# A change to a kernel

A Trainium2 kernel in raw Bass. Each change is traced through the code before it is run; then its result is given, and at the end why.

## The inputs

From the reference program:

~~~python
D_MODEL = 1024
BATCH = 1
SEQ = 1024
DEPTH = 2
N_EVEN = (DEPTH + 1) // 2
N_ODD = DEPTH // 2
HEAD_DIM = 64
ATTN_HEADS = D_MODEL // (2 * HEAD_DIM)
ATTN_KV_HEADS = max(1, ATTN_HEADS // 4)
WINDOW = 128
ATTN_BLOCK = 128
SSM_D_INNER = D_MODEL // 2
SSM_HEAD_DIM = 64
SSM_HEADS = SSM_D_INNER // SSM_HEAD_DIM
SSM_GROUPS = 2
SSM_D_STATE = 128
SSM_CONV = 4
SSM_CHUNK = 128
SSM_CONV_CH = SSM_D_INNER + 2 * SSM_GROUPS * SSM_D_STATE
Q_COLS = ATTN_HEADS * HEAD_DIM
KV_COLS = ATTN_KV_HEADS * HEAD_DIM
MIX_WIDTH = Q_COLS + SSM_D_INNER
IN_COLS = Q_COLS + 2 * KV_COLS + SSM_D_INNER + SSM_CONV_CH + SSM_HEADS
CONV_CH = D_MODEL
CONV_KERNEL = 31
MOE_GROUPS = 4
MOE_EXPERTS_PER_GROUP = 8
MOE_EXPERTS = MOE_GROUPS * MOE_EXPERTS_PER_GROUP
MOE_TOP_K = 2
EXPERT_FF = D_MODEL // 2
MOE_BLOCK = 128
RMS_EPS = 1e-6
LN_EPS = 1e-5
kernel_name = 'hybrid_swa_ssd_conformer_hmoe'
~~~

The reference program's inputs, by name, type and shape:

~~~text
x: float32 [1, 1024, 1024]
mix_norm_g: float32 [1, 1024]
w_in: float32 [1, 1024, 2312]
q_norm_g: float32 [1, 64]
k_norm_g: float32 [1, 64]
attn_sinks: float32 [1, 8]
ssm_conv_w: float32 [1, 4, 1024]
ssm_conv_b: float32 [1, 1024]
ssm_dt_bias: float32 [1, 8]
ssm_a_log: float32 [1, 8]
ssm_d: float32 [1, 8]
ssm_out_norm_g: float32 [1, 512]
w_out: float32 [1, 1024, 1024]
conv_norm_g: float32 [1, 1024]
conv_w_pw1: float32 [1, 1024, 2048]
conv_b_pw1: float32 [1, 2048]
conv_w_dw: float32 [1, 31, 1024]
conv_b_dw: float32 [1, 1024]
conv_ln_g: float32 [1, 1024]
conv_ln_b: float32 [1, 1024]
conv_w_pw2: float32 [1, 1024, 1024]
conv_b_pw2: float32 [1, 1024]
moe_norm_g: float32 [2, 1024]
moe_w_group: float32 [2, 1024, 4]
moe_b_group: float32 [2, 4]
moe_w_expert: float32 [2, 1024, 32]
moe_b_expert: float32 [2, 4, 8]
moe_w_gate_up: float32 [2, 32, 1024, 1024]
moe_w_down: float32 [2, 32, 512, 1024]
~~~

## The kernel

This version passes the check below. Parts that the changes do not touch are left out, as marked.

~~~python
from contextlib import ExitStack
import math
import numpy as np
import concourse.bass as bass
import concourse.mybir as mybir
from concourse.alu_op_type import AluOpType as ALU
F32 = mybir.dt.float32
I32 = mybir.dt.int32
BF16 = mybir.dt.bfloat16
ACT = mybir.ActivationFunctionType
AX = mybir.AxisListType
P = 128
D = 1024
T = 1024
NT = T // P
KD = D // P
DH = 64
NH = 8
NKV = 2
NS = 8
DI = 512
# ... lines 22 to 38 left out
TB = 32
# ... lines 40 to 53 left out
class Link:
    def __init__(self, eng, sem, per=None):
        self.eng, self.sem, self.per, self.base, self.n = eng, sem, per, 0, 0
    def begin(self, turn):
        if self.per is not None and self.n:
            assert self.n == self.per, (self.n, self.per)
        self.base, self.n = turn * self.per, 0
    def __call__(self, ins):
        self.n += 1
        ins.then_inc(self.sem, 1)
        self.eng.wait_ge(self.sem, self.base + self.n)
G_IN, CONV_B, CONV_W, G_SSM, G_QK, ROWS = 0, 1, 2, 6, 7, 8
def at(i, n=1):
    return bass.ds(i, n)
def wait(eng, sem, value):
    if not (isinstance(value, int) and value <= 0):
# ... lines 70 to 87 left out
class Trunk:
    def __init__(self, nc, ins, out):
        self.nc, self.i, self.out = nc, ins, out
    def build(self):
        nc = self.nc
        with ExitStack() as ctx:
            self.ctx = ctx
            sb = lambda name, shape, dt=F32: ctx.enter_context(nc.sbuf_tensor(name, shape, dt))
            self.x = sb("x_res", [P, NT, D])
            self.ident = sb("ident", [P, P])
            self.upper = sb("upper", [P, P])
            self.ones = sb("ones", [P, P])
            self.mhalf = sb("mhalf", [P, 16])
            self.ps = ctx.enter_context(nc.psum_tensor("ps", [P, 8, 512], F32))
            self.rows_loaded = ctx.enter_context(nc.semaphore("rows_loaded"))
# ... lines 103 to 108 stand in the diff
            self.dma_sems = [{n: ctx.enter_context(nc.semaphore(f"{n}_{layer}")) for n in (
                "table_made", "gathered0", "gathered1", "gathered2", "stored0", "stored1", "stored2", "stored3", "stored4", "stored5",
                "over_gathered", "over_stored", "gu_loaded0", "wd_loaded0")} for layer in range(2)]
            self.w_router = [sb("w_router", [P, KD, NR])] * 2
            self.b_router = [sb("b_router", [P, NR])] * 2
            self.g_moe = [sb("g_moe", [P, KD])] * 2
            self.g_exp = [sb("g_exp", [P, KD])] * 2
            self.m_ss, self.m_rstd = sb("m_ss", [P, NT]), sb("m_rstd", [P, NT])
# ... lines 117 to 140 left out
def load_router(k, sp, n):
    I = k.i
    with k.nc.allow_non_contiguous_dma(reason="router weights and a gain by channel"):
        sp.dma_start(k.w_router[n][:, :, 0:NG], I["moe_w_group"][n].rearrange("(k p) n -> p k n", p=P)).then_inc(k.router_loaded, 16)
        sp.dma_start(k.w_router[n][:, :, NG:NR], I["moe_w_expert"][n].rearrange("(k p) n -> p k n", p=P)).then_inc(k.router_loaded, 16)
        sp.dma_start(k.g_moe[n][:], I["moe_norm_g"][n].rearrange("(k p) -> p k", p=P)).then_inc(k.router_loaded, 16)
        sp.dma_start(k.g_exp[n][:], I["moe_norm_g"][n].rearrange("(p k) -> p k", k=KD)).then_inc(k.router_loaded, 16)
        sp.dma_start(k.b_router[n][:, 0:NG], I["moe_b_group"][n].partition_broadcast(P)).then_inc(k.router_loaded, 16)
        sp.dma_start(k.b_router[n][:, NG:NR], I["moe_b_expert"][n].rearrange("g e -> (g e)").partition_broadcast(P)).then_inc(k.router_loaded, 16)
def mixer(k):
    nc, x, ident, upper, ones, mhalf, ps = k.nc, k.x, k.ident, k.upper, k.ones, k.mhalf, k.ps
    I = k.i
    with ExitStack() as ctx:
        sb = lambda name, shape, dt=F32: ctx.enter_context(nc.sbuf_tensor(name, shape, dt))
        sem = semaphores(nc, ctx)
# ... lines 156 to 161 left out
        dt_bias = sb("dt_bias", [P, NS])
        a_coef = sb("a_coef", [P, NS])
        d_skip = sb("d_skip", [P, NS])
# ... lines 165 to 168 left out
        xT = sb("m_xT", [P, KD, P])
# ... lines 170 to 175 left out
        kd = sb("kd", [P, NKV, 2, DH])
# ... lines 177 to 188 left out
        esink = sb("esink", [P, 2, 4])
        den = sb("den", [P, 2, 4])
        rden = sb("rden", [P, 2, 4])
        pT = s[:, :, :, :].rearrange("p g j k -> p g (j k)").rearrange("p g (s j q) -> p g s j q", s=2, j=4)
        t_dt = sb("t_dt", [P, 4, NS])
        dt = sb("dt", [P, 2, NS])
        a = sb("a", [P, NS])
        acum = sb("acum", [P, NS])
# ... lines 197 to 202 stand in the diff
        xde = sb("xde", [P, NS, DH])
        xskip = sb("xskip", [P, DI])
        btm = sb("btm", [P, 2 * P])
        state = sb("state", [P, NS, DH])
        y = sb("y", [P, NS, DH])
        y2 = y[:, :, :].rearrange("p h d -> p (h d)")
        sq_q, sq_k = y2, kd[:, 0, :, :].rearrange("p a d -> p (a d)")
        y_ss = sb("y_ss", [P, 1])
        y_r = sb("y_r", [P, 1])
        ycat = sb("ycat", [P, D])
        yT = sb("m_yT", [P, KD, P])
        attn_T = (yT[:, 0:4, :], ycat[:, 0:DI].rearrange("p (k t) -> p k t", k=4))
        x0_loaded, x1_loaded, x_loaded, small_loaded = sem("x0_loaded"), sem("x1_loaded"), sem("x_loaded"), sem("small_loaded")
        wq_loaded, wkv_loaded, wz_loaded, wx_loaded = [sem("wq0_loaded"), sem("wq1_loaded")], sem("wkv_loaded"), sem("wz_loaded"), [sem("wx0_loaded"), sem("wx1_loaded")]
        par_loaded, xT_loaded, xT_scaled = sem("m_par_loaded"), sem("m_xT_loaded"), sem("m_xT_scaled")
        rstd_turned, rstd_stored, rstd_spread = sem("rstd_turned"), sem("rstd_stored"), sem("rstd_spread")
        wo_loaded = sem("wo_loaded")
        consts, ident_ready, act_consts = sem("consts"), sem("ident_ready"), sem("act_consts")
# ... lines 221 to 227 stand in the diff
        pv_out, y_out, yT_ready, x_added = sem("pv_out"), sem("y_out"), sem("yT_ready"), sem("x_added")
        qk_squared, qk_summed, qk_rstd, qk_normed = sem("qk_squared"), sem("qk_summed"), sem("qk_rstd"), sem("qk_normed")
# ... lines 230 to 235 stand in the diff
        halo_ready, s_masked = sem("halo_ready"), sem("s_masked")
        v_ready, mask_ready = sem("v_ready"), sem("mask_ready")
        dve_link, act_link, pool_link = sem("dve_link"), sem("act_link"), sem("pool_link")
        waited = sem("waited")
        tile_squared, tile_rstd = sem("tile_squared"), sem("tile_rstd")
        PJ0, PJ1, TR, S4, S5, B6, B7 = 0, 1, 2, 4, 5, 6, 7
        out_banks = lambda c: {NT - 2: (PJ1, PJ0), NT - 1: (B6, B7)}.get(c, (PJ1, B7)) if isinstance(c, int) else (PJ1, B7)
        def turns(eng, turn):
# ... lines 244 to 252 left out
        def _(sp):
            tiles = I["x"].rearrange("b (c p) d -> p (b c) d", p=P)
            w = I["w_in"].rearrange("a (k p) n -> p (a k) n", p=P)
            w_q = w_in[:, :, Q0:K0].rearrange("p (h k) n -> p h k n", h=2)
            sp.dma_start(x[:, 0, :], tiles[:, 0, :]).then_inc(x0_loaded, 16)
            sp.dma_start(xT[:], I["x_turned"][0]).then_inc(xT_loaded, 16)
# ... lines 259 to 264 left out
            sp.wait_ge(hT_ready, 2)
            sp.dma_start(xT[:], I["x_turned"][1]).then_inc(xT_loaded, 16)
            for half in range(2):
                sp.dma_start(w_x[:, :, 512 * half:512 * half + 512], w[:, :, 1280 + 512 * half:1792 + 512 * half]).then_inc(wx_loaded[half], 16)
            sp.dma_start(x[:, 2:NT, :], tiles[:, 2:NT, :]).then_inc(x_loaded, 16)
            for g in range(NKV):
                sp.dma_start(w_out[DH * g:DH * g + DH, 0:4, :], I["w_out"][0, 4 * DH * g:4 * DH * g + 4 * DH, :].rearrange("(k p) n -> p k n", p=DH)).then_inc(wo_loaded, 16)
            sp.dma_start(w_out[:, 4:8, :], I["w_out"][0, DI:D, :].rearrange("(k p) n -> p k n", p=P)).then_inc(wo_loaded, 16)
            sp.wait_ge(hT_ready, 4)
            sp.dma_start(xT[:], I["x_turned"][2]).then_inc(xT_loaded, 16)
            sp.wait_ge(rstd_ready, 3)
            with nc.allow_non_contiguous_dma(reason="roots by tile"):
# ... lines 277 to 286 stand in the diff
            sp.wait_ge(x1_projected, NT)
            load_first_gate_up(k, sp, 0)
        @block.gpsimd
        def _(pool):
            link = Link(pool, pool_link)
            pool.memset(ident[:], 0.0).then_inc(consts, 1)
            pool.memset(upper[:], 1.0).then_inc(consts, 1)
            pool.memset(mhalf[:], -0.5).then_inc(consts, 1)
            pool.memset(mask[:], 0.0).then_inc(consts, 1)
            pool.wait_ge(consts, 4)
            pool.affine_select(out=ident[:], in_=ident[:], compare_op=ALU.not_equal, fill=1.0, base=0,
                               pattern=[[-1, P]], channel_multiplier=1).then_inc(ident_ready, 1)
            pool.affine_select(out=upper[:], in_=upper[:], compare_op=ALU.is_ge, fill=0.0, base=0,
# ... lines 300 to 310 left out
            aff = dict(fill=NEG, base=0, pattern=[[-1, P]], channel_multiplier=1)
# ... lines 312 to 314 left out
            seen = dict(fill=NEG, base=0, pattern=[[1, P]], channel_multiplier=-1)
# ... lines 316 to 336 left out
            def dt_and_rows(c, p):
                pool.tensor_tensor(dt[:, p, :], t_dt[:, 3, :], t_dt[:, 2, :], ALU.add).then_inc(dt_ready, 1)
                pool.wait_ge(dt_ready, c + 1)
                pool.tensor_tensor(a[:], dt[:, p, :], a_coef[:], ALU.mult).then_inc(a_ready, 1)
# ... lines 341 to 346 left out
            def turn(c, p, nxt, nxt2, it):
                link.base, link.n = c * TURN_LINKS_POOL + first, 0
                pool.wait_ge(dec_ready, c + 1)
                pool.wait_ge(cb_out, c + 1)
                pool.tensor_tensor(mt[:, 0:4, :], dec[:, 0:4, :], cbm[:, 0:1, :].to_broadcast([P, 4, P]), ALU.mult).then_inc(mt_ready, 1)
                pool.tensor_tensor(mt[:, 4:8, :], dec[:, 4:8, :], cbm[:, 1:2, :].to_broadcast([P, 4, P]), ALU.mult).then_inc(mt_ready, 1)
                pool.wait_ge(xb_out, 2 * c + 2)
                pool.tensor_tensor(xde[:], xdt[:], se[:, 1, :].unsqueeze(2).to_broadcast([P, NS, DH]), ALU.mult).then_inc(xde_ready, 1)
                if nxt2:
                    pool.wait_ge(xT_loaded, 16 * (c + 3))
                    take_wait()
# ... lines 358 to 364 stand in the diff
                    pool.tensor_copy(v[:, 1 - p, :], kvd[:, P:2 * P]).then_inc(v_ready, 1)
                if p == 0:
                    pool.wait_ge(s_out, 2 * c + 2)
                    take_wait()
                    pool.tensor_copy(mask[:, 0, P:2 * P], mask[:, 1, 0:P]).then_inc(mask_ready, 1)
                pool.wait_ge(y_squared, c + 1)
                take_wait()
                link(pool.tensor_scalar(y_r[:], y_ss[:], 1.0 / DI, RMS_EPS, ALU.mult, ALU.add))
# ... lines 373 to 381 left out
        def _(act):
            act.dma_start(par[:], I["mixer_rows"]).then_inc(par_loaded, 16)
# ... lines 384 to 390 left out
            for dst, name in ((sinks, "attn_sinks"), (dt_bias, "ssm_dt_bias"), (a_coef, "ssm_a_log"), (d_skip, "ssm_d")):
                act.dma_start(dst[:], I[name][0, :].partition_broadcast(P)).then_inc(small_loaded, 16)
            def q_evacuate(c):
                act.wait_ge(q_projected, c + 1)
                if not (isinstance(c, int) and c == 0):
                    act.wait_ge(qk_turned, c)
                act.activation(q_raw[:], ps[:, PJ0, :], ACT.Copy).then_inc(q_out, 1)
                act.wait_ge(q_out, c + 1)
                if not (isinstance(c, int) and c < 2):
                    act.wait_ge(ycat_ready, c - 1)
                act.activation(sq_q, q_raw[:], ACT.Square).then_inc(qk_squared, 1)
            def kv_evacuate(c):
                act.wait_ge(kv_projected, c + 1)
                if not (isinstance(c, int) and c == 0):
# ... lines 405 to 408 left out
                if not (isinstance(c, int) and c == 0):
                    act.wait_ge(qk_turned, c)
# ... lines 411 to 414 left out
            def x_evacuate(c, p, half):
                done, out = (x0_projected, x0_out) if half == 0 else (x1_projected, x1_out)
                bank = PJ1 if half == 0 else PJ0
                act.wait_ge(done, c + 1)
                if not (isinstance(c, int) and c == 0):
                    act.wait_ge(halo_ready, c)
                act.activation(cb[:, 4 * half:4 * half + 4, SCONV - 1:], ps[:, bank, :].rearrange("p (k t) -> p k t", k=4),
# ... lines 422 to 427 left out
            def silus(c, p):
                act.wait_ge(z_out, c + 1)
                if not (isinstance(c, int) and c == 0):
# ... lines 431 to 433 left out
                if not (isinstance(c, int) and c == 0):
                    act.wait_ge(y_done, c)
# ... lines 436 to 462 left out
            def probs_evacuate(c, g):
                act.wait_ge(probs_turned, 2 * c + g + 1)
# ... lines 465 to 467 left out
            def turn(c, p, nxt, nxt2, it):
                link.base, link.n = 2 * c + 2, 0
                if nxt:
                    q_evacuate(c + 1)
                act.wait_ge(xb_turned, c + 1)
# ... lines 473 to 477 left out
                act.activation(se[:], sm[:], ACT.Exp).then_inc(se_ready, 1)
                act.activation(dec[:], seg[:], ACT.Exp).then_inc(dec_ready, 1)
# ... lines 480 to 499 left out
        def _(dve):
            def scale_first(c):
                dve.wait_ge(xT_loaded, 16 * c + 16)
                link(dve.tensor_tensor(xT[:], xT[:], par[:, :, G_IN:G_IN + 1].to_broadcast([P, KD, P]), ALU.mult))
            def normalise(c, row):
                for half in range(2):
                    dve.tensor_tensor(hT[:, 4 * half:4 * half + 4, :], xT[:, 4 * half:4 * half + 4, :], row.to_broadcast([P, 4, P]), ALU.mult).then_inc(hT_ready, 1)
            def normalise_first(c):
                dve.wait_ge(rstd_turned, c + 1)
                normalise(c, ps[:, B6 + c, 0:P].unsqueeze(1))
            def qk_norm(c):
# ... lines 511 to 514 left out
                dve.tensor_tensor(qn[:].rearrange("p (h d) -> p h d", d=DH), q_raw[:].rearrange("p (h d) -> p h d", d=DH),
                                  qk_r[:, 0:8].unsqueeze(2).to_broadcast([P, NH, DH]), ALU.mult).then_inc(qk_normed, 1)
                for g in range(NKV):
                    ins = dve.tensor_scalar(kd[:, g, :, :], kvd[:, g * DH:(g + 1) * DH].unsqueeze(1).to_broadcast([P, 2, DH]),
# ... lines 519 to 536 left out
            link = Link(dve, dve_link)
            dve.wait_ge(par_loaded, 16)
            scale_first(0)
            normalise_first(0)
            dve.wait_ge(hT_ready, 2)
            qk_norm(0)
            scale_first(1)
            convolve(0, 0, 0)
            dve.wait_ge(x1_projected, 1)
            normalise_first(1)
            convolve(0, 0, 1)
# ... lines 548 to 554 stand in the diff
                    dve.tensor_tensor(s[:, g, 2 * b:2 * b + 2, :], ps[:, S4 + b, :].rearrange("p (j q) -> p j q", j=2),
                                      mask[:, p:p + 1, :].to_broadcast([P, 2, 2 * P]), ALU.add).then_inc(s_masked, 1)
                dve.wait_ge(s_masked, 4 * c + 2 * g + 2)
                dve.tensor_reduce(m[:, g, :], s[:, g, :, :], AX.X, ALU.max).then_inc(s_out, 1)
                dve.wait_ge(s_out, 2 * c + g + 1)
                link(dve.tensor_tensor(m[:, g, :].rearrange("p (b j) -> p b j", b=2), m[:, g, :].rearrange("p (b j) -> p b j", b=2),
                                       sinks[:, 4 * g:4 * g + 4].rearrange("p (j b) -> p b j", b=2), ALU.max))
                dve.tensor_tensor(sinkm[:, g, :].rearrange("p (b j) -> p b j", b=2), sinks[:, 4 * g:4 * g + 4].rearrange("p (j b) -> p b j", b=2),
                                  m[:, g, :].rearrange("p (b j) -> p b j", b=2), ALU.subtract).then_inc(sinkm_ready, 1)
                dve.tensor_scalar(nm[:, g, :], m[:, g, :], -1.0, None, ALU.mult).then_inc(maxed, 1)
            def normalise_probs(c, g):
# ... lines 566 to 569 left out
                dve.tensor_tensor(s[:, g, :, :], s[:, g, :, :], rden[:, g, :].unsqueeze(2).to_broadcast([P, 4, 2 * P]), ALU.mult).then_inc(normed, 1)
            def yT_evacuate(c):
                dve.wait_ge(y_turned, c + 1)
                if not (isinstance(c, int) and c == 0):
                    dve.wait_ge(o_done, 2 * c)
                dve.tensor_tensor(yT[:, 4:8, :], ps[:, TR + 1, :].rearrange("p (k t) -> p k t", k=4),
                                  par[:, 4:8, G_SSM:G_SSM + 1].to_broadcast([P, 4, P]), ALU.mult).then_inc(yT_ready, 1)
            def add_to_x(c):
                for half, bank in enumerate(out_banks(c)):
                    dve.wait_ge(o_done, 2 * c + half + 1)
                    dve.tensor_tensor(x[:, at(c), 512 * half:512 * half + 512], ps[:, bank:bank + 1, :],
                                      x[:, at(c), 512 * half:512 * half + 512], ALU.add).then_inc(x_added, 1)
            def turn(c, p, nxt, nxt2, it):
                link.base, link.n = c * TURN + BEFORE, 0
# ... lines 584 to 589 stand in the diff
                    yT_evacuate(c - 1)
                dve.wait_ge(cb_done, c + 1)
                link(dve.tensor_copy(acum[:], ps[:, B6, 256:264]))
                dve.tensor_tensor(cbm[:], ps[:, B6, 0:256].rearrange("p (g l) -> p g l", g=2),
                                  upper[:, :].unsqueeze(1).to_broadcast([P, 2, P]), ALU.mult).then_inc(cb_out, 1)
                dve.wait_ge(xb_turned, c + 1)
                dve.wait_ge(dt_ready, c + 1)
                xs = ps[:, TR, :].rearrange("p (h d) -> p h d", d=DH)
                link(dve.tensor_tensor(xskip[:].rearrange("p (h d) -> p h d", d=DH), xs, d_skip[:].unsqueeze(2).to_broadcast([P, NS, DH]), ALU.mult))
                dve.tensor_tensor(xdt[:], xs, dt[:, p, :].unsqueeze(2).to_broadcast([P, NS, DH]), ALU.mult).then_inc(xb_out, 1)
# ... lines 600 to 613 stand in the diff
                scores(c, p, 1)
                normalise_probs(c, 0)
                if nxt:
                    qk_norm(c + 1)
                normalise_probs(c, 1)
                if nxt:
                    convolve(c + 1, 1 - p, 0)
                dve.wait_ge(pv_done, c + 1)
                if not (isinstance(c, int) and c < 2):
                    dve.wait_ge(o_done, 2 * c - 2)
                dve.tensor_copy(attn_T[p].rearrange("p (j b) t -> p b j t", b=2), ps[:, S4, :].rearrange("p (b j t) -> p b j t", b=2, j=2)).then_inc(pv_out, 1)
                dve.wait_ge(se_ready, c + 1)
                dve.wait_ge(y_done, c + 1)
                bc = lambda ap: ap.unsqueeze(2).to_broadcast([P, NS, DH])
                hd = lambda ap: ap.rearrange("p (h d) -> p h d", d=DH)
                link(dve.tensor_tensor(y[:], hd(ps[:, B6, :]), bc(se[:, 0, :]), ALU.mult))
                link(dve.tensor_tensor(state[:], state[:], bc(se[:, 2, :]), ALU.mult))
                link(dve.tensor_tensor(y[:], hd(ps[:, S5, :]), y[:], ALU.add))
                dve.tensor_tensor(state[:], hd(ps[:, B7, :]), state[:], ALU.add).then_inc(y_out, 1)
# ... lines 633 to 644 left out
                if nxt:
                    assert link.n == TURN, link.n
# ... lines 647 to 651 left out
        def _(pe):
            def project(c, p, bank, n0, n1, done):
                for j in range(KD):
                    mm = pe.matmul(ps[:, bank, 0:n1 - n0], hT[:, j, :], w_z[:, j, :] if n0 == Z0 else w_in[:, j, n0:n1], start=(j == 0), stop=(j == KD - 1))
                mm.then_inc(done, 1)
            def project_x(c, p, half, bank, done):
                for t in range(4 * half, 4 * half + 4):
                    for j in range(KD):
                        mm = pe.matmul(ps[:, bank, (t % 4) * P:(t % 4 + 1) * P], w_x[:, j, t * P:(t + 1) * P], hT[:, j, :],
# ... lines 661 to 663 left out
            def turn_rstd(c):
                pe.wait_ge(rstd_ready, c + 1)
                pe.transpose(ps[:, B6 + c, 0:P], rstd[:, c:c + 1].to_broadcast([P, P]), ident[:]).then_inc(rstd_turned, 1)
            turn_rstd(0)
            for half in range(2):
                pe.wait_ge(hT_ready, half + 1)
# ... lines 670 to 686 left out
            def scores(c, g):
# ... lines 688 to 691 left out
                mm.then_inc(scored, 1)
            def turn_probs(c, g):
                pe.wait_ge(normed, 2 * c + g + 1)
                for slot in range(2):
                    for j in range(4):
                        mm = pe.transpose(ps[:, TR + slot, j * P:(j + 1) * P], s[:, g, j, slot * P:(slot + 1) * P], ident[:])
                mm.then_inc(probs_turned, 1)
            def turn_y(c):
                pe.wait_ge(ycat_ready, c + 1)
                for j in range(4, KD):
                    mm = pe.transpose(ps[:, TR + j // 4, (j % 4) * P:(j % 4 + 1) * P], ycat[:, j * P:(j + 1) * P], ident[:])
                mm.then_inc(y_turned, 1)
            def project_part(c, p, half, j0, j1):
                bank = out_banks(c)[half]
                for j in range(j0, j1):
                    mm = pe.matmul(ps[:, bank, :], attn_T[p][:, j, :] if j < 4 else yT[:, j, :], w_out[:, j, 512 * half:512 * half + 512], start=(j == 0), stop=(j == KD - 1))
# ... lines 708 to 713 left out
                for half in range(2):
                    project_part(c, p, half, 0, KD)
            def turn(c, p, nxt, nxt2, it):
                first, second = isinstance(c, int) and c == 0, isinstance(c, int) and c < 2
                if not first:
                    pe.wait_ge(pv_out, c)
                    pe.wait_ge(y_out, c)
                pe.wait_ge(qk_normed, 2 * c + 2)
# ... lines 722 to 729 stand in the diff
                    project(c + 1, 1 - p, PJ0, Q0, K0, q_projected)
# ... lines 731 to 737 stand in the diff
                pe.wait_ge(qT_ready, 2 * c + 2)
                scores(c, 0)
                if not first:
                    pe.wait_ge(yT_ready, c)
                for t in range(6):
                    mm = pe.transpose(ps[:, TR + t // 4, (t % 4) * P:(t % 4 + 1) * P], sx[:, t, :], ident[:])
                mm.then_inc(xb_turned, 1)
                if nxt:
                    pe.wait_ge(x0_out, c + 1)
                if not second:
# ... lines 748 to 757 stand in the diff
                    pe.wait_ge(q_out, c + 2)
                    project(c + 1, 1 - p, PJ0, Z0, X0, z_projected)
                if not nxt:
                    pe.wait_ge(wo_loaded, 16 * 3)
                    pe.wait_ge(pv_out, c)
                    pe.wait_ge(yT_ready, c)
                    project_part(c - 1, 1 - p, 0, 0, KD)
                pe.wait_ge(xb_out, 2 * c + 2)
# ... lines 766 to 772 left out
                turn_probs(c, 1)
                pe.wait_ge(mt_ready, 2 * c + 2)
                for h in range(NS):
                    pe.matmul(ps[:, S5, h * DH:(h + 1) * DH], mt[:, h, :], xdt[:, h, :], start=True, stop=True)
                pe.wait_ge(s_out, 2 * c + 2)
                pe.wait_ge(v_ready, c + 1)
                pe.wait_ge(pT_ready, 4 * c + 4)
                for slot in range(2):
                    for g in range(NKV):
# ... lines 782 to 788 stand in the diff
                for g in range(2):
                    mm = pe.matmul(ps[:, B7, g * 256:(g + 1) * 256], btm[:, g * P:(g + 1) * P], xde[:, 4 * g:4 * g + 4, :].rearrange("p h d -> p (h d)"), start=True, stop=True)
                mm.then_inc(y_done, 1)
                if not nxt:
                    project_part(c - 1, 1 - p, 1, 4, KD)
                if nxt:
                    pe.wait_ge(z_out, c + 2)
                    project_x(c + 1, 1 - p, 1, PJ0, x1_projected)
                    pe.wait_ge(x0_out, c + 2)
# ... lines 798 to 809 left out
def moe(k, layer):
    nc, x, ident, upper, ones, mhalf, ps, I = k.nc, k.x, k.ident, k.upper, k.ones, k.mhalf, k.ps, k.i
# ... lines 812 to 821 left out
    with ExitStack() as ctx:
        sb = lambda name, shape, dt=F32: ctx.enter_context(nc.sbuf_tensor(f"{name}{layer}", shape, dt))
        sem = semaphores(nc, ctx, str(layer))
# ... lines 825 to 846 left out
        xT = sb("xT", [P, 2, KD, P])
# ... lines 848 to 867 left out
        both = early([P, NE, NT + 1], 1)
# ... lines 869 to 904 left out
        squared, rstd_ready, h_ready, x_turned, x_copied = sem("m_squared"), sem("m_rstd_ready"), sem("m_h_ready"), sem("m_turned"), sem("m_copied")
# ... lines 906 to 913 left out
        dve_link, pool_link = sem("m_dve_link"), sem("m_pool_link")
# ... lines 915 to 928 left out
        w_gu = I["moe_w_gate_up"][layer].rearrange("e (p k) n -> e p k n", p=P)
        w_down = I["moe_w_down"][layer].rearrange("e (p k) n -> e p k n", p=P)
        y_quarters = k.ybuf.rearrange("t (g n) -> (t g) n", g=4)
        LOGITS, TABLE, RANKS, TOTALS, SPREAD = 4, 5, 6, 7, 0
# ... lines 933 to 1035 left out
        def _(pool):
# ... lines 1037 to 1039 left out
            if not EARLY:
                pool.wait_ge(k.router_loaded, 16 * 6 * (layer + 1))
                pool.tensor_tensor(w_router[:, :, :], w_router[:, :, :], g_moe[:, :].unsqueeze(2).to_broadcast([P, KD, NR]), ALU.mult).then_inc(scaled, 1)
# ... lines 1043 to 1051 left out
            link(pool.affine_select(out=strict[:], in_=strict[:], compare_op=ALU.is_gt, fill=0.0, base=0,
                                    pattern=[[1, P]], channel_multiplier=-1))
            link(pool.iota(iota_i[:], [[1, P]], base=0, channel_multiplier=0))
            link(pool.iota(slot_ids[:], [[T, 2], [1, NT]], base=0, channel_multiplier=NT))
            link(pool.tensor_copy(eid[:], iota_i[:, 0:NE]))
            link(pool.tensor_copy(place[:, 0:FIXED], iota_i[:, 0:FIXED]))
            link(pool.iota(iota_i[:], [[TB // 2, 2], [TB, P // TB], [1, TB // 2]], base=0, channel_multiplier=0))
# ... lines 1059 to 1061 left out
            link(pool.tensor_tensor(fold[:], ident[:, 0:NE], ident[:, NE:2 * NE], ALU.add))
            for g in range(2, P // NE):
                link(pool.tensor_tensor(fold[:], fold[:], ident[:, NE * g:NE * g + NE], ALU.add))
            link(pool.memset(quarter_f[:], 0.0))
            for g in range(1, 4):
                link(pool.affine_select(out=quarter_f[:, g:g + 1], in_=ones[:, 0:1], compare_op=ALU.is_ge, fill=0.0, base=-TB * g,
# ... lines 1068 to 1070 left out
            link(pool.tensor_scalar(quarter[:], quarter[:], 4.0, None, ALU.subtract))
# ... lines 1072 to 1089 left out
            pool.tensor_tensor(V[:], M_flat, slot_next[:].unsqueeze(2).to_broadcast([P, 2 * NT, NE]), ALU.mult).then_inc(v_ready, 1)
# ... lines 1091 to 1127 left out
        def _(pe):
            def turn_x(i):
                if i - EARLY >= 2:
                    pe.wait_ge(x_copied, 2 * (i - EARLY) - 2)
                for j in range(KD):
                    mm = pe.transpose(ps[:, 2 * (i % 2) + j // 4, (j % 4) * P:(j % 4 + 1) * P], x[:, i, j * P:(j + 1) * P], ident[:])
                mm.then_inc(x_turned, 1)
            def route(i):
                pe.wait_ge(x_copied, 2 * (i - EARLY) + 2)
                for j in range(KD):
                    mm = pe.matmul(ps[:, LOGITS, i * NR:(i + 1) * NR], xT[:, i % 2, j, :], w_router[:, j, :], start=(j == 0), stop=(j == KD - 1))
# ... lines 1139 to 1165 left out
            def turn_tokens(buf, done, by_rank=True):
                for j in range(KD):
# ... lines 1168 to 1170 left out
                    mm = pe.transpose(columns, xg[:, buf, j * P:(j + 1) * P], ident[:])
# ... lines 1172 to 1177 left out
            def gate_up(n):
# ... lines 1179 to 1184 left out
                for j in range(KD):
                    for g in range(4):
                        mm = pe.matmul(ps[TB * g:TB * g + TB, GU + n % 2, 0:2 * P].rearrange("p (a f) -> p a f", a=2),
                                       xT[:, q % 2, j, TB * tl:TB * tl + TB],
# ... lines 1189 to 1212 left out
            def over(j):
# ... lines 1214 to 1217 left out
                for f in range(2 * KF):
                    for i in range(KD):
                        mm = pe.matmul(ps[:, GATE + f // KF, (f % KF) * P:(f % KF + 1) * P],
                                       wgu[OVER][:, i, :].rearrange("p (a f k) -> p a k f", a=2, k=KF)[:, f // KF, f % KF, :], xT[:, 0, i, :],
# ... lines 1222 to 1232 left out
        def _(dve):
            link = Link(dve, dve_link)
            tt, ts, stt = dve.tensor_tensor, dve.tensor_scalar, dve.scalar_tensor_tensor
            for i in range(EARLY, NT):
                dve.wait_ge(x_turned, i - EARLY + 1)
                for half in range(2):
                    dve.tensor_copy(xT[:, i % 2, 4 * half:4 * half + 4, :], ps[:, 2 * (i % 2) + half, :].rearrange("p (k t) -> p k t", k=4)).then_inc(x_copied, 1)
            by_group = lambda ap: ap.unsqueeze(2).to_broadcast([P, NT, NG])
            by_member = lambda ap: ap.unsqueeze(2).to_broadcast([P, NT, EG])
            in_tiles = lambda ap, n: ap.unsqueeze(1).to_broadcast([P, NT, n])
            in_slots = lambda ap, n: ap.unsqueeze(1).to_broadcast([P, 2 * NT, n])
            dve.wait_ge(consts, 2)
            dve.wait_ge(rstd_ready, 1)
            if EARLY:
                tt(L[:, 0:EARLY, :], L[:, 0:EARLY, :], rstd[:, 0:EARLY].unsqueeze(2).to_broadcast([P, EARLY, NR]), ALU.mult).then_inc(dve_link, 1)
                link.n += 1
            dve.wait_ge(routed, NT - EARLY)
            link(tt(L[:, EARLY:NT, :], ps[:, LOGITS, EARLY * NR:NT * NR].rearrange("p (i n) -> p i n", i=NT - EARLY),
                    rstd[:, EARLY:NT].unsqueeze(2).to_broadcast([P, NT - EARLY, NR]), ALU.mult))
# ... lines 1252 to 1254 left out
            tt(ge[:], G, by_group(gm[:]), ALU.subtract).then_inc(ge_in, 1)
# ... lines 1256 to 1259 left out
            link(tt(E[:].rearrange("p i (e g) -> p i e g", g=NG), L[:, :, NG:NR].rearrange("p i (g e) -> p i e g", g=NG),
                    go[:].unsqueeze(2).to_broadcast([P, NT, EG, NG]), ALU.mult))
            link(dve.tensor_reduce(in_group[:], E[:].rearrange("p i (e g) -> p i e g", g=NG), AX.X, ALU.add))
            for j in range(2):
# ... lines 1264 to 1268 left out
                ins = tt(M[:, j, :, :].rearrange("p i (g e) -> p i g e", g=NG), go[:].unsqueeze(3).to_broadcast([P, NT, NG, EG]),
                         met[:].unsqueeze(2).to_broadcast([P, NT, NG, EG]), ALU.mult)
                if j == 0:
                    ins.then_inc(dve_link, 1)
# ... lines 1273 to 1278 left out
            tt(ex[:], top[1][:], top[0][:], ALU.subtract).then_inc(ex_in, 1)
# ... lines 1280 to 1284 left out
            tt(rank[:], ps[:, RANKS, 0:NE * NT].rearrange("p (e i) -> p e i", i=NT), pre[:, :, 0:NT], ALU.add).then_inc(dve_link, 1)
            link.n += 1
            dve.wait_ge(dve_link, link.base + link.n)
            tt(V_rank[:, 0:NT, :], M[:, 0, :, :], rank[:].rearrange("p e i -> p i e"), ALU.mult).then_inc(dve_link, 1)
# ... lines 1289 to 1291 left out
            for j in range(2):
                tt(R[:, NT * j:NT * j + NT, :], pos_row[:, :].unsqueeze(1).to_broadcast([P, NT, P]),
                   rank_sel[:, NT * j:NT * j + NT].unsqueeze(2).to_broadcast([P, NT, P]), ALU.is_equal).then_inc(rows_ready, 1)
            link(stt(out=key[:], in0=counts, scalar=float(NE), in1=desc[:], op0=ALU.mult, op1=ALU.add))
            late = key[:, FIXED:NE]
            link(tt(cmp[:, 0:NSORT, 0:NSORT], late.unsqueeze(1).to_broadcast([P, NSORT, NSORT]), late.unsqueeze(2).to_broadcast([P, NSORT, NSORT]), ALU.is_gt))
# ... lines 1298 to 1300 left out
            def row_index(tab, q0, q1):
                ts(empty[:, q0:q1], tab, 0.0, float(PAD), ALU.is_equal, ALU.mult).then_inc(dve_link, 1)
# ... lines 1303 to 1308 left out
            for half in range(2):
                dve.tensor_copy(tabT_rows[:].rearrange("p b (g h t) -> p h b g t", h=2, t=TB // 2)[:, half, :, :, :],
                                ps[:, TABLE, half * P // 2:(half + 1) * P // 2].rearrange("p (b t) -> p b t", t=TB // 2).unsqueeze(2)
                                .to_broadcast([P, P // TB, 4, TB // 2])).then_inc(tab_ready, 1)
# ... lines 1313 to 1321 left out
            link(tt(cmp[:], eid[:, :].unsqueeze(2).to_broadcast([P, NE, NE]), place[:, :].unsqueeze(1).to_broadcast([P, NE, NE]), ALU.is_equal))
            dve.wait_ge(spread, 2)
            row_index(ps[:, TOTALS, FIXED:NE], FIXED, NE)
            link(tt(cmp[:], cmp[:], eid[:, :].unsqueeze(1).to_broadcast([P, NE, NE]), ALU.mult))
            dve.wait_ge(spread, 3)
            rows = ps[:, RANKS, 0:P // TB * NE].rearrange("p (b e) -> p b e", e=NE)
            link(ts(empty_y[:], rows, 0.0, float(PAD), ALU.is_equal, ALU.mult))
            link(stt(out=yf[:], in0=rows, scalar=4.0, in1=empty_y[:], op0=ALU.mult, op1=ALU.add))
            ts(yidx[:], yf[:], quarter[:, 0:1], None, ALU.add).then_inc(y_index, 1)
            def xT_evacuate(p, tokens, out):
                for half in range(2):
                    tt(xT[:, p, 4 * half:4 * half + 4, 0:tokens], ps[:, TRN + half, :].rearrange("p (k t) -> p k t", k=4)[:, :, 0:tokens],
                       g_exp[:, 4 * half:4 * half + 4].unsqueeze(2).to_broadcast([P, 4, tokens]), ALU.mult).then_inc(out, 1)
# ... lines 1335 to 1354 left out
            def count_overflow():
                cap = cap_e[:, FIXED:NE]
                dve.memset(cap_e[:, 0:FIXED], float(CAP[0])).then_inc(dve_link, 1)
# ... lines 1358 to 1362 left out
                link(tt(excess[:], counts, cap_e[:], ALU.subtract))
# ... lines 1364 to 1366 left out
            def place_overflow():
                link(dve.tensor_tensor_scan(incl[:], one_row[:], extra[:], 0.0, ALU.mult, ALU.add))
                link(dve.tensor_copy(n_over[:], incl[:, NE - 1:NE]))
                link(tt(cmp[:], incl[:].unsqueeze(1).to_broadcast([P, MAX_OVER, NE]), eid[:].unsqueeze(2).to_broadcast([P, MAX_OVER, NE]), ALU.is_le))
# ... lines 1371 to 1373 left out
                link(tt(shift[:], incl[:], extra[:], ALU.subtract))
                link(stt(out=shift[:], in0=shift[:], scalar=float(P), in1=cap_e[:], op0=ALU.mult, op1=ALU.subtract))
# ... lines 1376 to 1417 left out
def load_conformer_rows(k, sp):
    I = k.i
    for at0, name, n in ((0, "conv_w_dw", TAPS), (C_GAIN, "conv_norm_g", 1), (C_BA, "conv_b_pw1", 2),
                         (C_BDW, "conv_b_dw", 1), (C_LNG, "conv_ln_g", 1), (C_LNB, "conv_ln_b", 1)):
        src = I[name][0] if n == TAPS else I[name].rearrange("a (n d) -> (a n) d", d=D)
        for half in range(2):
            sp.dma_start(k.c_rows[C_ROWS * half + at0:C_ROWS * half + at0 + n, :], src[:, D // 2 * half:D // 2 * half + D // 2]).then_inc(k.rows_loaded, 16)
def conformer(k):
    nc, x, ident, mhalf, ps, I = k.nc, k.x, k.ident, k.mhalf, k.ps, k.i
# ... lines 1427 to 1451 left out
    with ExitStack() as ctx:
        sb = lambda name, shape, dt=F32: ctx.enter_context(nc.sbuf_tensor(name, shape, dt))
        sem = semaphores(nc, ctx)
# ... lines 1455 to 1499 left out
        def _(sp):
# ... lines 1501 to 1504 left out
            sp.dma_start(w_pw2[:, :, :], I["conv_w_pw2"].rearrange("a (k p) n -> p (a k) n", p=P)).then_inc(pw2_loaded, 16)
            for v in range(2, VISITS):
                sp.wait_ge(lin_done, units_to[v - 2])
                load_conformer_w(k, sp, channels_of[v], v % 2)
                if v == CT // 2:
                    load_router(k, sp, 1)
# ... lines 1511 to 1516 left out
        def _(pe):
# ... lines 1518 to 1541 left out
            def turn_conv(i):
# ... lines 1543 to 1547 left out
                for j in range(CT):
                    mm = pe.transpose(ps[:, TURN1 + j // 4, (j % 4) * P:(j % 4 + 1) * P], conv[:, j, i * P:(i + 1) * P], ident[:])
                mm.then_inc(turned1, 1)
            def turn_back(i):
# ... lines 1552 to 1555 left out
                for j in range(CT):
                    mm = pe.transpose(ps[:, TURN2 + j // 4, (j % 4) * P:(j % 4 + 1) * P], un[:, j // 2, (j % 2) * P:(j % 2 + 1) * P], ident[:])
# ... lines 1558 to 1566 left out
            def turn_rows(t, half):
# ... lines 1568 to 1574 left out
                for j in range(4):
                    mm = pe.transpose(ps[:, R_TURN, j * P:(j + 1) * P], x[:, t, (4 * half + j) * P:(4 * half + j + 1) * P], ident[:])
# ... lines 1577 to 1585 left out
            for j in range(CT // 2):
                mm = pe.transpose(ps[:, PARAM, j * 2 * C_ROWS:(j + 1) * 2 * C_ROWS], k.c_rows[0:2 * C_ROWS, j * P:(j + 1) * P], ident[0:2 * C_ROWS, 0:2 * C_ROWS])
# ... lines 1588 to 1643 left out
        def _(act):
# ... lines 1645 to 1655 left out
            def spread(i):
# ... lines 1657 to 1659 left out
                act.activation(by_stream(scale[:, i % 2, :]), in_turn(ident[:]), ACT.Copy, scale=rstd[:, i:i + 1]).then_inc(scale_ready, 1)
# ... lines 1661 to 1734 left out
        def _(pool):
# ... lines 1736 to 1743 left out
            for i in range(NT):
                pool.dma_start(x[:, i, :], I["conv_b_pw2"][0, :].partition_broadcast(P), accum_op=ALU.add).then_inc(biased, 16)
# ... lines 1746 to 1764 left out
            pool.tensor_tensor(w_router[:, :, :], w_router[:, :, :], g_moe[:, :].unsqueeze(2).to_broadcast([P, KD, NR]), ALU.mult).then_inc(r_scaled, 1)
# ... lines 1766 to 1771 left out
        def _(dve):
# ... lines 1773 to 1779 left out
            def hT_evacuate(i):
                dve.wait_ge(turned, i + 1)
                dve.tensor_tensor(hT[:, 0:4, HALF * (i // HT):HALF * (i // HT) + HALF].rearrange("p j (s t) -> p j s t", s=2)[:, :, :, P // 2 * (i % HT):P // 2 * (i % HT) + P // 2],
                                  ps[:, TURN1 + 2 * (i % 2), :].rearrange("p (j s t) -> p j s t", j=4, s=2),
                                  par[:, 0:4, C_GAIN:C_GAIN + 1].unsqueeze(3).to_broadcast([P, 4, 2, P // 2]), ALU.mult).then_inc(hT_low, 1)
# ... lines 1785 to 1821 left out
            def convolve(n):
                c, k0, k1 = PIECES[n]
                base, width = steps_to(n), k1 - k0
# ... lines 1825 to 1831 left out
                dve.tensor_tensor(dd[:, 0, low:high], odd[:, low - 1:high - 1], even[:, low:high], ALU.subtract).then_inc(tapped, 1)
                dve.tensor_tensor(dd[:, 1, low:high], odd[:, low:high], even[:, low:high], ALU.subtract).then_inc(tapped, 1)
                for q in range(PAIRS):
# ... lines 1835 to 1839 left out
                    else:
                        dve.wait_ge(tapped, base + 2 + q - 1)
# ... lines 1842 to 1844 left out
                dve.wait_ge(tapped, base + 2 + PAIRS)
# ... lines 1846 to 1848 left out
                for r in range(taps[1]):
                    for s in range(2):
                        if r < taps[s]:
                            q = r + 1 - s
                            dve.wait_ge(tapped, base + 2 + PAIRS + 1 + (2 * r + s - 1 - (r == taps[0]) if r else 0))
# ... lines 1854 to 1898 left out
def turned_layouts(inputs):
    x_turned = np.asarray(inputs["x"]).reshape(NT, P, KD, P).transpose(0, 3, 2, 1)
    rows = np.zeros((ROWS, D), np.float32)
    rows[G_IN] = np.asarray(inputs["mix_norm_g"]).reshape(D)
    rows[CONV_B] = np.asarray(inputs["ssm_conv_b"]).reshape(D)
    rows[CONV_W:CONV_W + SCONV] = np.asarray(inputs["ssm_conv_w"]).reshape(SCONV, D)
    rows[G_SSM] = np.tile(np.asarray(inputs["ssm_out_norm_g"]).reshape(DI), 2)
    rows[G_QK, 0:P] = np.tile(np.asarray(inputs["q_norm_g"]).reshape(DH), 2)
    rows[G_QK, P:2 * P] = np.tile(np.asarray(inputs["k_norm_g"]).reshape(DH), 2)
    return {"x_turned": x_turned, "mixer_rows": rows.reshape(ROWS, KD, P).transpose(2, 1, 0)}
def kernel(**inputs):
# ... lines 1910 to 1913 left out
    for name, a in list({n: inputs[n] for n in INPUTS}.items()) + list(turned_layouts(inputs).items()):
        a = np.ascontiguousarray(a)
        arrays[f"in_{name}"] = a
        aps[name] = nc.dram_tensor(f"in_{name}", a.shape, mybir.dt.from_np(a.dtype), kind="ExternalInput").ap()
    out = nc.dram_tensor("out", (1, T, D), F32, kind="ExternalOutput").ap()
# ... lines 1919 to 1921 left out
~~~

## The check

Each version is built for the chip and then run in the instruction-level simulator with its race detector on. The run must end, and the outputs must be finite and agree with the reference within bounds. A version can fail by a data race, a semaphore race, a deadlock, NaN or inf, wrong values, a read of memory that it has not written, or a refusal by the build. The simulator fills memory that was never written with NaN and refuses most reads of bytes that still belong to an earlier tile.

## Change 1, to the kernel above

~~~diff
--- before.py
+++ after.py
@@ -103,6 +103,7 @@
             self.router_loaded = ctx.enter_context(nc.semaphore("router_loaded"))
             self.w_loaded = [ctx.enter_context(nc.semaphore(f"w_loaded{p}_")) for p in range(2)]
             self.rstd_rows = nc.dram_tensor("rstd_by_tile", (NT, P), F32).ap()
+            self.decay_rows = nc.dram_tensor("decay_rows", (2, NS, P), F32).ap()
             self.token_slot = nc.dram_tensor("token_slot", (MAX_OVER * P, 1), I32).ap()
             self.hbuf = nc.dram_tensor("h_rows", (T, D), F32).ap()
             self.ybuf = nc.dram_tensor("y_rows", (2 * T, D), F32).ap()
@@ -197,6 +198,8 @@
         sm = sb("sm", [P, 3, NS])
         se = sb("se", [P, 3, NS])
         seg = sb("seg", [P, NS, P])
+        rows = seg
+        acum_T = sb("acum_T", [NS, P])
         dec = mt = seg
         cbm = sb("cbm", [P, 2, P])
         xdt = sb("xdt", [P, NS, DH])
@@ -221,7 +224,7 @@
         x_squared, rstd_ready, hT_ready = sem("x_squared"), sem("rstd_ready"), sem("hT_ready")
         qk_turned, q_projected, kv_projected = sem("qk_turned"), sem("q_proj"), sem("kv_proj")
         z_projected, x0_projected, x1_projected = sem("z_proj"), sem("x0_proj"), sem("x1_proj")
-        xb_turned, cb_done, scored, rows_done, probs_turned = sem("xb_turned"), sem("cb_done"), sem("scored"), sem("rows_done"), sem("probs_turned")
+        xb_turned, cb_done, scored, probs_turned = sem("xb_turned"), sem("cb_done"), sem("scored"), sem("probs_turned")
         pv_done, y_done, y_turned, o_done = sem("pv_done"), sem("y_done"), sem("y_turned"), sem("o_done")
         q_out, kv_out, z_out, x0_out, x1_out = sem("q_out"), sem("kv_out"), sem("z_out"), sem("x0_out"), sem("x1_out")
         qT_ready, xb_out, cb_out, s_out, rows_out, pT_ready = sem("qT_ready"), sem("xb_out"), sem("cb_out"), sem("s_out"), sem("rows_out"), sem("pT_ready")
@@ -230,6 +233,7 @@
         maxed, sinkm_ready, probs_ready, esink_ready = sem("maxed"), sem("sinkm_ready"), sem("probs_ready"), sem("esink_ready")
         se_ready, den_ready, normed = sem("se_ready"), sem("den_ready"), sem("normed")
         t_dt_ready, soft_ready, dt_ready, a_ready = sem("t_dt_ready"), sem("soft_ready"), sem("dt_ready"), sem("a_ready")
+        acum_kept, rows_stored, rows_spread = sem("acum_kept"), sem("rows_stored"), sem("rows_spread")
         seg_ready, dec_ready, mt_ready, xde_ready = sem("seg_ready"), sem("dec_ready"), sem("mt_ready"), sem("xde_ready")
         conv_done, sx_ready, zs_ready = sem("conv_done"), sem("sx_ready"), sem("zs_ready")
         y2_ready, y_squared, y_rstd, ycat_ready = sem("y2_ready"), sem("y_squared"), sem("y_rstd"), sem("ycat_ready")
@@ -277,10 +281,18 @@
                 sp.dma_start(k.rstd_rows.rearrange("n p -> p n")[:, 2:NT], rstd[:, 2:NT]).then_inc(rstd_stored, 16)
             sp.wait_ge(rstd_stored, 16)
             sp.dma_start(rstd_rows[:, 2:NT, :].rearrange("p n t -> p (n t)"), k.rstd_rows[2:NT, :].rearrange("n p -> (n p)").partition_broadcast(P)).then_inc(rstd_spread, 16)
-            load_router(k, sp, 0)
-            for c in range(3, NT):
-                sp.wait_ge(hT_ready, 2 * c)
-                sp.dma_start(xT[:], I["x_turned"][c]).then_inc(xT_loaded, 16)
+            for c in range(NT):
+                sp.wait_ge(acum_kept, c + 1)
+                sp.dma_start(k.decay_rows[c % 2], acum_T[:]).then_inc(rows_stored, 16)
+                sp.wait_ge(rows_stored, 16 * c + 16)
+                if c:
+                    sp.wait_ge(y_done, c)
+                sp.dma_start(rows[:, :, :].rearrange("p h l -> p (h l)"), k.decay_rows[c % 2].rearrange("h l -> (h l)").partition_broadcast(P)).then_inc(rows_spread, 16)
+                if 1 <= c < NT - 2:
+                    sp.wait_ge(hT_ready, 2 * c + 4)
+                    sp.dma_start(xT[:], I["x_turned"][c + 2]).then_inc(xT_loaded, 16)
+                if c == 1:
+                    load_router(k, sp, 0)
             sp.wait_ge(z_projected, NT)
             load_first_down(k, sp, 0)
             sp.wait_ge(x0_projected, NT)
@@ -358,7 +370,7 @@
                     pool.tensor_tensor(xT[:], xT[:], par[:, :, G_IN:G_IN + 1].to_broadcast([P, KD, P]), ALU.mult).then_inc(xT_scaled, 1)
                 if nxt:
                     qk_rstd_and_dt(c + 1)
-                    pool.wait_ge(rows_done, c + 1)
+                    pool.wait_ge(cb_done, c + 1)
                     dt_and_rows(c + 1, 1 - p)
                     pool.wait_ge(pv_done, c + 1)
                     take_wait()
@@ -548,7 +560,7 @@
             halo(0, 0)
             dve.wait_ge(small_loaded, 16 * 4)
             dve.wait_ge(rstd_spread, 16)
-            BEFORE, TURN = link.n, 15
+            BEFORE, TURN = link.n, 14
             def scores(c, p, g):
                 dve.wait_ge(scored, 2 * c + g + 1)
                 for b in range(2):
@@ -584,6 +596,9 @@
                 dve.wait_ge(qk_turned, c + 1)
                 dve.tensor_scalar(qT[:], ps[:, S4, :].rearrange("p (j q) -> p j q", j=4), par[:, 0, G_QK:G_QK + 1], DH ** -0.5, ALU.mult, ALU.mult).then_inc(qT_ready, 1)
                 dve.tensor_scalar(kT[:, :, p, :], ps[:, S5, 0:256].rearrange("p (j q) -> p j q", j=2), par[:, 1, G_QK:G_QK + 1], None, ALU.mult).then_inc(qT_ready, 1)
+                if not (isinstance(c, int) and c == 0):
+                    dve.wait_ge(rows_stored, 16 * c)
+                dve.tensor_copy(acum_T[:], ps[0:NS, S5, 2 * P:3 * P]).then_inc(acum_kept, 1)
                 if not (isinstance(c, int) and c < 2):
                     add_to_x(c - 2)
                 if not (isinstance(c, int) and c == 0):
@@ -600,14 +615,11 @@
                 if p == 0:
                     dve.wait_ge(mask_ready, it + 1)
                 scores(c, p, 0)
-                dve.wait_ge(rows_done, c + 1)
-                for g, bank in ((0, B7), (1, B6)):
-                    rows = ps[:, bank, :].rearrange("p (h l) -> p h l", h=4)
-                    dve.tensor_copy(sm[:, 2, 4 * g:4 * g + 4].unsqueeze(2), rows[:, :, P - 1:P]).then_inc(dve_link, 1)
-                    for h in range(4):
-                        dve.tensor_scalar(seg[:, 4 * g + h, :], rows[:, h, :], acum[:, 4 * g + h:4 * g + h + 1], 0.0,
-                                          ALU.subtract, ALU.min).then_inc(rows_out, 1)
-                link.n += 2
+                dve.wait_ge(rows_spread, 16 * (c + 1))
+                dve.tensor_copy(sm[:, 2, :].unsqueeze(2), rows[:, :, P - 1:P]).then_inc(dve_link, 1)
+                for h in range(NS):
+                    dve.tensor_scalar(seg[:, h, :], rows[:, h, :], acum[:, h:h + 1], 0.0, ALU.subtract, ALU.min).then_inc(rows_out, 1)
+                link.n += 1
                 dve.wait_ge(dve_link, link.base + link.n)
                 link(dve.tensor_copy(sm[:, 0, :], acum[:]))
                 dve.tensor_tensor(sm[:, 1, :], sm[:, 2, :], acum[:], ALU.subtract).then_inc(seg_ready, 1)
@@ -722,8 +734,9 @@
                 for j in range(4):
                     pe.transpose(ps[:, S4, j * P:(j + 1) * P], qn[:, j * P:(j + 1) * P], ident[:])
                 for g in range(NKV):
-                    mm = pe.transpose(ps[:, S5, g * P:(g + 1) * P], kd[:, g, :, :].rearrange("p a d -> p (a d)"), ident[:])
-                mm.then_inc(qk_turned, 1)
+                    pe.transpose(ps[:, S5, g * P:(g + 1) * P], kd[:, g, :, :].rearrange("p a d -> p (a d)"), ident[:])
+                pe.wait_ge(a_ready, c + 1)
+                pe.matmul(ps[0:NS, S5, 2 * P:3 * P], a[:], upper[:], start=True, stop=True).then_inc(qk_turned, 1)
                 if nxt:
                     pe.wait_ge(x1_out, c + 1)
                     pe.wait_ge(hT_ready, 2 * c + 4)
@@ -731,7 +744,6 @@
                 if not first:
                     turn_y(c - 1)
                 pe.wait_ge(sx_ready, c + 1)
-                pe.wait_ge(a_ready, c + 1)
                 for g in range(2):
                     pe.matmul(ps[:, B6, g * P:(g + 1) * P], sx[:, 4 + g, :], sx[:, 6 + g, :], start=True, stop=True)
                 pe.matmul(ps[:, B6, 256:264], upper[:], a[:], start=True, stop=True).then_inc(cb_done, 1)
@@ -748,10 +760,6 @@
                     pe.wait_ge(x_added, 2 * c - 2)
                 if nxt:
                     project(c + 1, 1 - p, PJ1, K0, Z0, kv_projected)
-                pe.wait_ge(cb_out, c + 1)
-                for h in range(NS):
-                    mm = pe.transpose(ps[:, B7 if h < 4 else B6, (h % 4) * P:(h % 4 + 1) * P], acum[:, h:h + 1].to_broadcast([P, P]), ident[:])
-                mm.then_inc(rows_done, 1)
                 pe.wait_ge(s_out, 2 * c + 1)
                 scores(c, 1)
                 if nxt:
@@ -782,7 +790,6 @@
                         mm = pe.matmul(ps[DH * g:DH * g + DH, S4, :], v[:, slot, g * DH:(g + 1) * DH], pT[:, g, slot, :, :].rearrange("p j q -> p (j q)"),
                                        start=(slot == 0), stop=(slot == 1))
                 mm.then_inc(pv_done, 1)
-                pe.wait_ge(rows_out, 8 * c + 8)
                 for g in range(2):
                     pe.matmul(ps[:, B6, g * 256:(g + 1) * 256], sx[:, 6 + g, :], state[:, 4 * g:4 * g + 4, :].rearrange("p h d -> p (h d)"), start=True, stop=True)
                 pe.wait_ge(xde_ready, c + 1)
~~~

### Trace

1. The diff, hunk by hunk.
 - New DRAM buffer `decay_rows` (2, NS, P).
 - `rows = seg` aliases the [P, NS, P] SBUF buffer, already shared with `dec` and `mt`. New `acum_T` [NS, P] takes 512 bytes per partition.
 - Semaphore `rows_done` goes. `acum_kept`, `rows_stored` and `rows_spread` come.
 - SP: a loop over eight tiles stores `acum_T`, spreads it into `rows`, loads xT tiles 3 to 7, and loads the router at c = 1.
 - Pool: the wait before `dt_and_rows(c + 1)` becomes `cb_done`.
 - DVE: `TURN` goes from 15 to 14. `acum_T` is copied from `ps[0:NS, S5, 2 * P:3 * P]`. The decay loop reads SBUF rows.
 - PE: a matmul of `a` and `upper` into S5 carries `qk_turned`. The wait on `a_ready` moves up. The eight row transposes into B7/B6 go, with the waits on `cb_out` and `rows_out`.

2. Arithmetic of the new rows. The matmul gives out[h, l] as the sum over s of a[s, h]·upper[s, l], which is the transposed `acum`. The output is 8 partitions by 128 columns, fp32, inside one bank. The broadcast puts acum[l, h] at rows[p, h, l] on every partition, which is what the removed transposes gave. No value error shows here. `start=True` clears written bits in S5 quadrant 0, but the kd transposes before it are finished results, not an open sum.

3. DRAM and the store. For c = 0, `acum_kept` reaches 1, the store brings `rows_stored` to 16, and SP waits for 16 before the spread reads slot 0. For c = 1, slot 1 and the value 32. For c = 2, slot 0 is written again after `acum_kept` reaches 3, which DVE reaches only after its wait for `rows_spread` at 16 and 32 in turns 0 and 1. For c = 7, the values are 8 and 128. DVE overwrites `acum_T` after `dve.wait_ge(rows_stored, 16 * c)`. Each semaphore has one DMA in flight, and each wait is for its full count of 16.

4. Does the spread overwrite `seg` while `mt` is in use? For c = 1, SP waits `y_done` at 1. That increment sits on the last B7 matmul of turn 0, after the S5 matmuls that read `mt`. The Trainium skill on the tensor engine says matmuls complete in program order. PE had also waited `mt_ready`, which follows Pool's reads of `dec`. `sp.wait_ge(y_done, c)` closes it.

5. xT loads. SP trips 1 to 5 load tiles 3 to 7, with `hT_ready` 6, 8, 10, 12, 14, the same numbers as the old loop. Pool in turn 1 needs `xT_loaded` 64, from SP trip 1. That trip needs `acum_kept` 2 and `y_done` 1, neither of which rests on the part of Pool turn 1 after the wait. No cycle appears. The router load is only later in time; its printed readers wait on `router_loaded` or come in later blocks.

6. Removed waits, B6 and B7. Did `rows_out` guard anything besides the old rows? The state matmul writes B6 after `mt_ready` at 2c + 2. Pool had waited `cb_out` at c + 1, and that DVE instruction follows the `acum` copy from B6, so B6 is covered. For B7, PE has the wait `x_added, 2 * c - 2` and, at the turn's start, `y_out, c`. Pool's `cb_done` wait comes after both matmuls reading `a`, so rewriting `a` is ordered as well.

7. Links. The decay block now has one plain increment instead of two, so 15 becomes 14, agreeing with `link.n += 1`. The copy into `acum_T` uses its own semaphore and adds no link.

8. In-place decay on DVE. `sm[:, 2, :]` reads column 127 of every row, then `seg[:, h, :]` overwrites it, with no wait between. Could the write pass the read? The vector engine is a strict FIFO, and a single in-place `tensor_scalar` reads each element before writing it. The copy is ahead of the writes, and the skill's measured hazard is a read after a write, not this direction. How the race detector treats this write after read is not printed, so a small doubt stays.

9. S5's new reader. DVE in turn c issues, in order: qT from S4 with `qT_ready`, kT from S5 columns 0 to 255 with `qT_ready`, then `dve.tensor_copy(acum_T[:], ps[0:NS, S5, 2 * P:3 * P]).then_inc(acum_kept, 1)`. Who writes S5 next? PE has `pe.wait_ge(qT_ready, 2 * c + 2)` and then `scores(c, 0)`. DVE's `scores` reads the results as `ps[:, S4 + b, :]` split `j=2`, so for b = 1 all 512 columns of S5 are written, columns 256 to 383 on partitions 0 to 7 among them.

10. Does anything hold that write until the copy has ended? At c = 0, `qT_ready` reaches 2 when kT is done, and the copy comes after that. PE's printed waits in between are `x1_out`, `hT_ready`, `sx_ready` and `qT_ready`. None is raised by DVE after the copy in that turn. `acum_kept` is waited on only by SP. `yT_ready` is waited on after the scores. Four lines inside PE's `scores` are left out, but they are unchanged and so cannot name the new semaphore.

11. A middle turn, c = 3: `qT_ready` 8 releases PE, while DVE may first stall on `rows_stored` 48 and then copy. `x_added` 4 is awaited only after the scores. At c = 7, `qT_ready` 16 releases PE in the same way. So the copy from S5 and the score matmul into S5 are unordered in every turn. The skill on PSUM says that a tensor-engine write and a vector read on one bank and quadrant at once are a collision, and here the bytes overlap too. If the write lands first, `acum_T` takes scores instead of sums.

12. Weighing. The S5 pair is unordered on every turn, from turn 0, and a race detector judges by ordering rather than timing. The DVE overwrite of step 8 is a weaker suspicion of the same class. Wrong decays would be a later consequence. No deadlock, space or operand problem was found. The forecast is a data race on PSUM bank S5 between the `acum_T` copy and `scores(c, 0)`.

Verdict before the run: it fails with a data race (chance of passing: 6 in 100).

### Result

The version failed with a data race.

~~~text
PsumBankConflict: PSUM bank conflict (core 0): PE WRITE(ps) and the earlier DVE READ(ps) both use PSUM bank 5, partitions 0-31, and nothing orders them: the earlier instruction is DVE instruction #47 and engine PE is only synchronized with DVE instructions through #46.
Prior Instruction I-918 : DVE TensorCopy out=[dt.float32@acum_T_set:[[128, 8], [1, 128]]] in=[dt.float32@ps_set+2816:[[4096, 8], [1, 128]]]  update:S[acum_kept]++1
Current Instruction I-2038 :  PE Matmult out=[dt.float32@ps_set+2560:[[4096, 128], [1, 256]]] in=[dt.float32@kT_set+32768:[[512, 64], [1, 256]], dt.float32@qT_set+32768:[[512, 64], [1, 128]]] start_tensor_calc=True stop_tensor_calc=True tile_size=(64, 128) tile_position=(64, 0) 
~~~

## Trying a fix

Steps 9 to 11 found it: the current instruction, PE's Matmult I-2038 at `ps_set+2560`, is the S5 half of `scores(c, 0)`; the prior I-918, DVE instruction #47, is the `acum_T` copy at `+2816`. PE knows DVE only through #46, so it needs `acum_kept`.

~~~diff
--- before.py
+++ after.py
@@ -749,4 +749,5 @@
                 pe.matmul(ps[:, B6, 256:264], upper[:], a[:], start=True, stop=True).then_inc(cb_done, 1)
                 pe.wait_ge(qT_ready, 2 * c + 2)
+                pe.wait_ge(acum_kept, c + 1)
                 scores(c, 0)
                 if not first:
~~~

The copy in turn c raises `acum_kept` to c + 1, so both score matmuls into S5 now follow it. The copy itself waits for `rows_stored` at 16c, raised by the store of the previous turn, which needs nothing from the scores of turn c; no cycle follows. Later increments come from DVE after the counted one, so the second waiter is safe. The write after read on `seg` and left-out uses of the removed waits remain small risks. Chance of passing: 83 in 100.

The patched version failed with a data race.

~~~text
RaceCondition: Single-core race (core 0)
WRITE(seg) without proper synchronization with prior op READ(seg) which is DVE instruction #58, but this WRITE is only synchronized with DVE instructions through #55.
Prior Instruction I-940 : DVE TensorCopy wait:S[rows_spread]>=16 out=[dt.float32@sm_set+16:[[24, 128], [1, 8]]] in=[dt.float32@seg_set+127:[[1024, 128], [128, 8]]]  update:S[dve_link]++1
Current Instruction I-941 : DVE TensorScalarPtr out=[dt.float32@seg_set:[[1024, 128], [1, 128]]] in=[dt.float32@seg_set:[[1024, 128], [1, 128]], dt.float32@acum_set:[[8, 128], [1, 1]], 0] op0=AluOpType.subtract reverse0=False op1=AluOpType.min reverse1=False apply_transpose=False is_tensor_scalar_addr=False is_scalar_tensor_tensor=False is_tensor_tensor_scan=False negate_second_output=False  update:S[rows_out]++1
~~~

### A second try, on top of the first

The S5 conflict is gone; the run now shows another fault it hid, the one step 8 doubted. The prior I-940, DVE instruction #58, reads column 127 of all eight rows (`seg_set+127`, step 128) into `sm[:, 2, :]`. The current I-941 is the h = 0 `tensor_scalar`, which writes `seg[:, 0, :]`, column 127 included, while DVE is synchronized with itself only through #55. Change 1 made `rows = seg`; the old rows lay in PSUM, so the write touched nothing that the copy read. The copy raises `dve_link`, but `dve.wait_ge(dve_link, link.base + link.n)` stands after the eight writes. The repair has to bring that wait before them. `link(...)` around the copy does so and still counts one. Each h then reads and writes only its own row, so nothing further is needed between them.

~~~diff
--- before.py
+++ after.py
@@ -617,9 +617,7 @@
                 scores(c, p, 0)
                 dve.wait_ge(rows_spread, 16 * (c + 1))
-                dve.tensor_copy(sm[:, 2, :].unsqueeze(2), rows[:, :, P - 1:P]).then_inc(dve_link, 1)
+                link(dve.tensor_copy(sm[:, 2, :].unsqueeze(2), rows[:, :, P - 1:P]))
                 for h in range(NS):
                     dve.tensor_scalar(seg[:, h, :], rows[:, h, :], acum[:, h:h + 1], 0.0, ALU.subtract, ALU.min).then_inc(rows_out, 1)
-                link.n += 1
-                dve.wait_ge(dve_link, link.base + link.n)
                 link(dve.tensor_copy(sm[:, 0, :], acum[:]))
                 dve.tensor_tensor(sm[:, 1, :], sm[:, 2, :], acum[:], ALU.subtract).then_inc(seg_ready, 1)
~~~

The copy has completed before any of the eight in-place writes starts, so every row's last column is read first. The link count stays one for this copy, and `TURN` stays 14. The later `sm` subtraction is still ordered after the copy. The remaining risk is another hidden pair, in later turns or in left-out lines that leaned on the removed `rows_done` or `rows_out` waits; the printed waits on `y_done`, `mt_ready` and `cb_out` appear to cover those. Chance of passing: 84 in 100.

The patched version passed the check.

The passing run confirms the S5 order and the moved wait together; the patched version was not run on a chip. It cures the S5 fault and gives the `seg` pair the order that the check asks for. The decay rows still come by way of DRAM. It gives up PE's freedom to start `scores(c, 0)` before the copy ends, and DVE's to issue the eight writes unwaited. "Both score matmuls" in the first forecast rests on left-out lines.

## Why change 1 failed

The rule that decides the first fault is the one in the message: PE and DVE on one bank and the same partitions need an order, even on disjoint columns. The Trainium skill on PSUM gives it per bank and 32-partition quadrant. Before the change, kT was the last printed S5 reader ahead of the scores, so `qT_ready` covered them.

The second fault falls under the check's rule that a write to bytes which an earlier compute instruction reads needs a completed wait or an explicit drain in between, on one engine such as DVE too.

A chip could be harmed by the first: the skill reports error status and wrong read data even on disjoint columns, when the accesses coincide. For the second pair nothing here shows harm on a chip, whose vector queue is in order; there the last patch may only quiet the check.

The trace in hindsight. The forecast was right. Steps 9 and 10 decided it: the copy follows both `qT_ready` increments, and no printed PE wait before the scores covers it. Step 11's "the bytes overlap too" holds, likely, for a later score matmul into columns 256 to 511; the reported one writes columns 0 to 255 and shares only the bank and the partitions with the copy. All but the last line of the body of PE's `scores` is left out; step 9 inferred its write from DVE's read of the whole bank, and the first message confirms a write to bank 5.

Step 8's small doubt was answered once the S5 pair was ordered: the check does refuse the write after read on the in-place rows. Step 8's account of the queue's order was not enough for it. The passing run had both patches in it, so it reported none of the trace's other new orders as a fault.

To carry over. When a change adds a reader of a PSUM bank, check that the next access by another engine to that bank and quadrant is ordered after it, even if the columns differ: by an increment from that reader, from a later compute instruction or a drain of its in-order queue, or from something that has waited for it. When it makes two names share a buffer, look again at every read that a write now follows, on the same engine too.
